# A change to a kernel

A Trainium2 kernel in raw Bass. Each change is traced through the code before it is run; then its result is given, and at the end why.

## The inputs

From the reference program:

~~~python
D_MODEL = 1024
BATCH = 1
SEQ = 512
DEPTH = 2
N_MEM = 256
N_MIXERS = 2
N_A = (DEPTH + 1) // 2
N_B = DEPTH // 2
MIX_WIDTH = D_MODEL
MEM_HEADS = 4
MEM_HEAD_DIM = MIX_WIDTH // 4 // MEM_HEADS
MEM_WIDTH = MEM_HEADS * MEM_HEAD_DIM
MIXER_WIDTH = MIX_WIDTH - MEM_WIDTH
GLA_HEADS = 4
GLA_DV = MIXER_WIDTH // GLA_HEADS
GLA_DK = GLA_DV // 2
GLA_HK = GLA_HEADS * GLA_DK
GLA_GATE_RANK = 16
GLA_GATE_TAU = 16.0
GLA_CHUNK = 64
GLA_IN = 2 * GLA_HK + MIXER_WIDTH + GLA_GATE_RANK + MEM_WIDTH + MIX_WIDTH
DIL_GROUPS = ((128, 1), (512, 4), (2048, 16))
DIL_HEADS = 6
DIL_HEAD_DIM = MIXER_WIDTH // DIL_HEADS
DIL_IN = len(DIL_GROUPS) * 3 * MIXER_WIDTH + MEM_WIDTH + MIX_WIDTH
ROPE_THETA = 500000.0
ROPE_DIM = DIL_HEAD_DIM // 4
NORM_EPS = 1e-6
CTX_LEN = 256
GRID_W = 64
HG_WIDTH = D_MODEL // 2
HG_DIM = 128
HG_HEADS = HG_WIDTH // HG_DIM
CHUNK = 64
DA_WIDTH = D_MODEL // 4
DA_HEADS = 4
DA_V = DA_WIDTH // DA_HEADS
DA_QK = DA_V // 2
Q_BLOCK = 128
FT_GROUPS = 4
def setup_inputs(seed=0):
    out = dict(first_inputs(seed))
    for name, value in second_inputs(seed + 1).items():
        if name != "x":
            out[name + "_2"] = value
    return out
def setup_inputs(seed=0):
    import zlib
    import numpy as np
    out = dict(_drawn_inputs(seed))
    spreads = {}
    factors = {'mem_norm_w': 8.0,
     'norm_w': 2.813,
     'b_gate': 2.694,
     'gla_norm_w': 5.505,
     'norm_g_2': 3.02,
     'hg_lb_logits_2': 8.0,
     'hg_onorm_2': 8.0,
     'da_subln_2': 8.0}
    for name, (base, spread) in spreads.items():
        noise = np.random.default_rng([zlib.crc32(name.encode()), seed]).standard_normal(out[name].shape)
        drawn = base * np.exp(spread * noise) if base else spread * noise
        out[name] = __import__('jax').numpy.asarray(drawn.astype(out[name].dtype))
    for name, factor in factors.items():
        out[name] = (out[name] * factor).astype(out[name].dtype)
    return out
~~~

## The kernel

This version passes the check below. Parts that the changes do not touch are left out, as marked.

~~~python
import math
import itertools
from collections import Counter
from contextlib import ExitStack
import numpy as np
import concourse.bass as bass
from concourse import mybir
F32 = mybir.dt.float32
F32R = mybir.dt.float32r
BF16 = mybir.dt.bfloat16
U16 = mybir.dt.uint16
U32 = mybir.dt.uint32
# ... lines 13 to 97 left out
        self.steps, self.count = [], Counter()
    def add(self, kind, *key):
        self.count[kind] += 1
        self.steps.append((kind, self.count[kind], key))
        return self.count[kind]
class Ring:
    def __init__(self, *aps):
        self.aps, self.until, self.busy, self.i = list(aps), [() for _ in aps], [False] * len(aps), 0
# ... lines 106 to 116 left out
        self.until[j], self.busy[j] = points, False
# ... lines 118 to 120 left out
    def wait_ge(self, name, value):
        if self.met.get(name, 0) < value:
            self.met[name] = value
            self.o.wait_ge(self.sems(name), value)
# ... lines 125 to 171 left out
        self.slot, self.view, self.ready, self.until, self.loads = slot, view, ready, until, loads
class Proj:
    def __init__(self, out, pairs, need, until, copies, free, beside=None):
        self.beside = beside
        self.out, self.pairs, self.need, self.until, self.copies, self.free = out, pairs, need, until, copies, free
# ... lines 177 to 181 left out
        self.banks, self.until, self.hn = (0, 1, 2, 3), (), None
# ... lines 183 to 186 left out
        self.state, self.q_ready, self.steps, self.lv, self.am, self.slots = {}, {}, [], {}, {}, {}
        self.cum, self.kt, self.dec, self.begun = {}, {}, {}, False
def build(nc, A, out, dump=None):
    with ExitStack() as ctx:
        made = {}
        def sem(name):
            if name not in made:
                made[name] = ctx.enter_context(nc.semaphore("s_" + name))
            return made[name]
        PS = ctx.enter_context(nc.psum_tensor("PS", [128, 8, 512], F32))[:, :, :]
# ... lines 197 to 204 left out
        BMOD = sb("BMOD", 96)
        MOD = sb("MOD", 2 * 96)
        MISC = sb("MISC", 128)
        STAT = sb("STAT", 64 * 8)
        X = sb("X", 4096)
        XC = sb("XC", 2048)
# ... lines 211 to 240 left out
        CV = MISC[:, 64:80].rearrange("p (k c) -> p k c", c=2)
# ... lines 242 to 253 left out
        bank = lambda b: PS[:, b, :]
# ... lines 255 to 258 left out
        P = Plan()
        wslots = {i: WR[:, 4096 * i:4096 * (i + 1)] for i in range(2)}
        wslots.update({f"q{i}": WR[:, 1024 * i:4096] for i in range(4)})
        wuntil, wloads, wturn = {i: () for i in wslots}, Counter(), [0]
        quarters = [f"q{i}" for i in range(4)]
# ... lines 264 to 266 left out
        def join_slot():
            wuntil[0] = tuple({x: 1 for q in quarters for x in wuntil[q]})
# ... lines 269 to 271 left out
        def load(src, kt, n, slot=None):
            if slot is None:
                slot = wturn[0] % 2
                wturn[0] += 1
            src = src if isinstance(src, list) else [(0, n, src)]
            v = wslots[slot][:, 0:kt * n].rearrange("p (k n) -> p k n", k=kt)
            loads = [(v[:, :, lo:lo + w], a if kt == 0 else a.rearrange("(k p) n -> p k n", p=128)) for lo, w, a in src]
            wloads[slot] += 16 * len(loads)
            c = Chunk(slot, v, (f"w{slot}", wloads[slot]), wuntil[slot], loads)
            P.add("load", c)
            return c
# ... lines 283 to 289 left out
        def proj(out_, pairs, chunk, need, until, copies, free=(), beside=None):
# ... lines 291 to 297 left out
            for eng, *_ in copies:
                count = copies_a if eng == "a" else copies_d
# ... lines 300 to 307 left out
        def tok(act_k, i, chunk, c0, n, ring, need, dst, eng, scale=None, free=(), K=8):
# ... lines 309 to 313 left out
        def feat(act_k, lo, hi, chunk, c0, m, ring, need, dst, eng, scale=None, free=(), K=8):
# ... lines 315 to 341 left out
        def dump_now(name, ap):
            if dump is not None:
                fence()
                P.add("dump", dump(name, ap), ap, P.count["fence"])
# ... lines 346 to 356 left out
        for l in range(2):
            w = load(A["w_memkv"][l], 8, 512)
# ... lines 359 to 399 left out
        def gate_job(wcols, ring, need, slots=(None,)):
            n = 512 // len(slots)
            ws = [load(wcols(0, n), 8, n, slots[0])]
            for c in range(1024 // n):
                if c + 1 < 1024 // n:
                    ws.append(load(wcols((c + 1) * n, n), 8, n, slots[(c + 1) % len(slots)]))
                for i in range(4):
                    j, bk, until = ring.take()
                    for p in proj(bk[:, 0:n], [(hk(k)[:, 128 * i:128 * i + 128], ws[c].view[:, k, :]) for k in range(8)], ws[c], need, until,
# ... lines 409 to 411 left out
                    ring.done(j, *p.done)
# ... lines 413 to 415 left out
        def project_out(BRv, nb, tiles, gain, extra, W, copies, finish, need=None, r=None, between=None):
# ... lines 417 to 433 left out
            got = turned(tiles[0])
            for i in tiles:
                points, got = got, turned(i + 1) if i + 1 in tiles else None
                ps, bs = [], []
                for c, w in enumerate(W):
                    b = 4 + (2 * i + c) % 4
                    steps = proj(bank(b), [(src(k)[:, 128 * i:128 * i + 128], w.view[:, k, :]) for k in range(8)], w, points,
                                 out_until.get(b, ()), copies(i, c, bank(b)))
# ... lines 442 to 449 left out
        turn_counts, out_until = Counter(), {}
        def add_x(i, c, bk):
            o = X3[:, i, 512 * c:512 * c + 512]
            return [("d", o, bk, "add")]
        def out_weights(wout):
            return [load(wout[:, 512 * c:512 * c + 512], 8, 512) for c in range(2)]
# ... lines 456 to 481 stand in the diff
        BR1 = ar.get(4096).rearrange("p (i n) -> p i n", i=4)
        QM1 = ar.get(1024).rearrange("p (f n) -> p f n", f=2)
        qkf = ar.get(8 * 512).rearrange("p (f n) -> p f n", f=8)
        VG = ar.get(4 * 768).rearrange("p (i n) -> p i n", i=4)
        LGA = ar.get(4 * 512).rearrange("p (f n) -> p f n", f=4)
        R64, CAUSAL, MODH = ar.get(512), ar.get(64).bitcast(U32), ar.get(128)
# ... lines 488 to 494 left out
        n = P.count["fence"]
# ... lines 496 to 498 left out
        mods = modulation(0, MODH, 7, [1, 0, 1, 0] + [1] * 8, 4)
        th = norms([Norm(X3[:, i, :], [HT3], 128 * i, vec("norm"), None, [("x", 16)]) for i in range(4)])
        r = banks(0, 1, 2, 3, 4, 5, 6)
        for b_ in range(4):
            r.until[b_] = (("norm_m", 2 * P.count["norm2"]),)
        wa = A["w_in_a"][0]
        for j in range(2):
            w = load(wa[:, 384 * j:384 * j + 384], 8, 384, j)
            next(mods)
            for h in range(4):
                feat(hk, 0, 512, w, 96 * h, 96, r, th, qkf[0:96, 4 * j + h, :], eng_of(h), 96.0 ** -0.5 if j == 0 else None)
                if h:
                    next(mods)
            next(mods)
        w = load(wa[:, 1536:1808], 8, 272, 0)
        next(mods)
        gl_ready = feat(hk, 0, 512, w, 0, 16, r, th, GL[0:16, :], "d").done
        for f in range(2):
            feat(hk, 0, 512, w, 16 + 128 * f, 128, r, th, QM1[:, f, :], eng_of(f))
            next(mods)
# ... lines 519 to 522 left out
        next(mods)
        next(mods)
        for c0, n in ((768, 512), (1280, 256)):
            w = load(wa[:, c0:c0 + n], 8, n, 1 if n == 512 else 0)
            if n == 512:
                next(mods)
            for i in range(4):
                tok(hk, i, w, 0, n, r, th, VG[:, i, c0 - 768:c0 - 768 + n], eng_of(i))
                if n == 512:
                    next(mods)
# ... lines 533 to 581 left out
        gla_ends, updates = {}, [0]
        split_slot()
        grings = [banks(0), banks(1), banks(2, 3), banks(4, 5)]
        gates = gate_job(lambda lo, n: wa[:, 1808 + lo:1808 + lo + n], banks(6), th, ["q0", "q2"])
# ... lines 586 to 588 left out
        for _ in with_some(with_some(rounds(lanes), gates, 0.55), mods, 1.2):
            pass
        for _ in itertools.chain(gates, mods):
# ... lines 592 to 608 left out
        def rec_bufs(K, V, nt, nd, mask, early, late, products, weights, decays):
            TT = 128 * nt
            def own(get):
                return dict(SP=[Ring(get(nt * V)) for _ in range(nd)], QH=[Ring(get(TT)) for _ in range(nd)], DEC=[Ring(decays.pop()) for _ in range(nd)])
            both = dict(KH=Ring(early(TT)), KT=[Ring(early(K * nt)) for _ in range(nd)], mask_need=mask)
            first = own(early)
            both.update(X=Ring(*[late(7 * 256) for _ in range(3)]), M=Ring(*[late(1024) for _ in range(2)], *products), A=Ring(*weights))
            second = own(late)
            both.update(mask=[late(256) for _ in range(nd)])
            return [dict(both, **first), dict(both, **second)]
        def prepare(H, before=None):
            K, V, nt, b = H.K, H.V, H.nt, H.b
            for d, (k, lg, rev, order) in enumerate(H.dirs):
# ... lines 622 to 625 left out
                jd, dec, dec_until = b["DEC"][d].take()
                H.kt[d], H.dec[d] = kt, dec
                H.state[d] = dict(sp=sp[0:K, 0:nt * V].rearrange("p (i n) -> p i n", n=V), until=sp_until, at={})
                H.slots[d] = (jt, js, jq, jd)
# ... lines 630 to 635 left out
                got = []
                for a in range(0, nt, 4):
# ... lines 638 to 641 left out
                    got.append(("hp_v", m))
                    yield
                b["KH"].done(jk, ("hp_t", m))
                H.state[d]["kt_ready"] = got[-1]
# ... lines 646 to 648 left out
            for g0 in range(0, len(H.steps), per):
# ... lines 650 to 654 left out
                for s_, (a, d) in enumerate(some):
# ... lines 656 to 658 left out
                    H.state[d]["last"] = ("hp_u", m)
                    b["KT"][d].done(H.slots[d][0], ("hp_g", n))
                    b["DEC"][d].done(H.slots[d][3], ("hp_u", m))
# ... lines 662 to 708 left out
        def output_end(H, i, n, j, bk):
            m = P.add("hoe", H, i, bk, n)
            H.out.done(j, ("hoe", m))
        def recur(H):
            late = None
            nd = len(H.dirs)
            for u in range(len(H.units)):
                i, d = H.units[u]
                if u + 1 < len(H.units):
                    levels_weigh(H, u + 1)
                if u + 2 < len(H.units):
                    levels_begin(H, u + 2)
                yield
                if u + 1 < len(H.units):
# ... lines 723 to 733 stand in the diff
            output_end(H, *late)
            for d in range(nd):
                H.b["SP"][d].done(H.slots[d][1], ("ho", late[1]))
                H.b["QH"][d].done(H.slots[d][2], ("ho", late[1]))
        def scale_cols(cols, l, j, gc):
            for who in range(2):
# ... lines 740 to 753 left out
        P.add("ld", "dm", DM, A["k_const"][:, CW["dil"][0]:CW["dil"][1]], P.count["fence"], ())
        normed = [("norm_m", 2 * P.count["norm2"])]
# ... lines 756 to 762 left out
        oring.until[0] = out_until[7]
# ... lines 764 to 766 left out
        def head_project(h):
# ... lines 768 to 770 left out
            for s_ in range(3):
                w = load([(128 * gg, 128, wb[:, 2304 * gg + 768 * s_ + 128 * h:2304 * gg + 768 * s_ + 128 * h + 128])
                          for gg in range(3)], 8, 384)
                for i in range(4):
# ... lines 775 to 778 left out
                    steps = proj(bk[:, 0:384], [(hk(k)[:, 128 * i:128 * i + 128], w.view[:, k, :]) for k in range(8)], w, ths[i], until,
# ... lines 780 to 855 left out
        w = load(wb[:, 6912:7168], 8, 256)
# ... lines 857 to 860 left out
        tring.until[1], oring.until[0] = r.until
        thc = [norm_end(v) for v in ctx_norms]
        sall_until[0] = (("norm_m", 2 * P.count["norm2"]),)
# ... lines 864 to 876 left out
        P.add("ld", "fw", FW, A["final_norm_w"].rearrange("(o n) -> o n", o=1).broadcast_to([128, 1024]), P.count["fence"], ())
# ... lines 878 to 893 left out
        def residual_rows(GV, cl, dgs, l, j, gc, ring):
            for who in range(2):
                n = P.add("rr_c", cl[:, 8 * who:8 * who + 8], modcol(l, j, who), gc)
                for half in range(2):
                    m = P.add("rg", cl[:, 8 * who + 4 * half:8 * who + 4 * half + 4], dgs[half], n)
                yield
                for half in range(2):
                    j_, bk, until = ring.take()
                    eng = eng_of(half)
                    P.add("rr", GV[:, who, 512 * half:512 * half + 512], dgs[half], m - 1 + half, bk, until, eng)
                    rr_counts[eng] += 1
                    ring.done(j_, ("rr_" + eng, rr_counts[eng]))
            yield
        rr_counts = Counter()
        def add_normed(y, i, GV, need, junk):
# ... lines 909 to 915 stand in the diff
        def attention_stage(l, tiles, QKT, DV, BR, PAs, PTds, SQ, fill):
            def product(a):
                P.add("df_o", a)
                if a.h == 3:
                    P.add("df_q", a, SQ)
            jobs = []
            for i in tiles:
                for h in range(4):
                    a = Att()
                    a.i, a.h, a.l = i, h, l
                    a.spans, a.k0, a.nk = ([(0, 512), (512, 768)], 0, 6) if i < 4 else ([(512, 768)], 4, 2)
# ... lines 927 to 950 left out
        for l in range(2):
            both = l == 0
            nt = 6 if both else 4
# ... lines 954 to 968 left out
            w = load(w2[:, 2560:3072], 8, 512)
# ... lines 970 to 989 left out
            w = load(w2[:, 3072:3584], 8, 512)
            n, need = P.count["fence"], (("norm_s", P.count["norm2"]),)
            P.add("ld", "spill", XSP[:, 0:4096], X, n, need)
            spilled[0] += 16
            if both:
                P.add("ld", "spill", XSP[:, 4096:6144], XC, n, need)
# ... lines 996 to 1005 left out
            for who, (n, name, tiles0, off) in enumerate(((T, "k_dft", 0, 0), (TC, "k_dftc", 4, 512))):
                if who and not both:
# ... lines 1008 to 1011 left out
                for c in range(2):
                    v = k3(tabs[c].view, kt)
# ... lines 1014 to 1026 left out
            n, ar.at = P.count["fence"], base
            sets = []
            for b_ in range(2):
                def get(n, b_=b_):
                    if b_:
                        return X[:, 768 * n:768 * n + 768] if n < 5 else XC[:, 768 * (n - 5):768 * (n - 4)]
                    return EX[:, 768 * n:768 * n + 768] if n < 5 else ar.get(768)
                t6 = [get(n) for n in range(7)]
                sets.append((t6[0], t6[1:3], t6[3:5], t6[5].rearrange("p (i n) -> p i n", i=6), t6[6].rearrange("p (i n) -> p i n", i=6)))
            w1, third = wslots[1], ar.get(768)
            sets.append((w1[:, 0:768], [w1[:, 768 * j:768 * j + 768] for j in (1, 2)], [w1[:, 768 * j:768 * j + 768] for j in (3, 4)],
                         third.rearrange("p (i n) -> p i n", i=6), BR[:, :, 384:512]))
            set_until = [(), (("spill", spilled[0]),), ()]
            early, beside = Arena(at=early_at), Arena(at=ar.at, size=early_at)
            def late(cols):
# ... lines 1042 to 1047 stand in the diff
            hpair, hturn, hout = Ring(pair(0), pair(2)), banks(4, 6) if both else banks(4, 6, 7), banks(5)
            heads = []
            for h in range(4):
                QF, KF, LG, VH, GH = sets[h % 3]
                H = Head(128, 128, 6, QF, [(KF[0], LG[0], 0, [4, 5, 0, 1, 2, 3]), (KF[1], LG[1], 1, [5, 4, 3, 2, 1, 0])],
                         [VH[:, i, :] for i in range(6)], list(range(nt)), hb[h % 2], hpair, hturn if h else prr, hout)
# ... lines 1054 to 1058 left out
            def project(h, prep=iter(()), prr=prr, slots=None, both=both, l=l, sets=sets, heads=heads, th=th, set_until=set_until):
                QF, KF, LG, VH, GH = sets[h % 3]
                H = heads[h]
                free = set_until[h % 3]
                ws = [early_w[h]] if h in early_w else []
                def weights(n):
                    while len(ws) <= min(n, 4):
                        ws.append(load(pieces(h)[len(ws)], 8, 128, slots(h)[len(ws)]))
                    return ws[n] if n < 5 else None
                if slots is None:
                    w = load([(128 * j, 128, a) for j, a in enumerate(pieces(h)[:3])], 8, 384)
                    ws += [Chunk(w.slot, w.view[:, :, 128 * j:128 * j + 128], w.ready, w.until, ()) for j in range(3)]
                else:
                    weights(1)
                if not both:
                    P.add("qzero", QF[:, 512:768], free)
                qn = 768 if both else 512
                def one(n, sp1, o, got):
                    lo, hi = sp1
                    j, bk, until = prr.take()
                    w = weights(n)
                    for p in proj(bk[:, 0:hi - lo], [(w.view[:, k, :], hk(k)[:, lo:hi]) for k in range(8)], w, th, until,
                                  [("a", o[:, lo:hi], bk[:, 0:hi - lo], None)], free):
                        if hi - lo == 512:
                            yield
                    prr.done(j, *p.done)
                    got += p.done
                    if slots:
                        weights(n + 2)
                    yield
                zs, qs = [], []
                for d in range(2):
                    for sp1 in spans:
                        yield from one(d, sp1, LG[d], zs)
                for sp1 in spans if both else spans[:1]:
                    yield from one(2, sp1, QF, qs)
                for d in range(2):
                    P.add("hg", LG[d], KF[d], zs[2 * d + 1], free)
                nq = P.add("hq", QF[:, 0:qn], qs[-1])
                n = P.count["hg"]
                yield
                for d in range(2):
                    P.add("hg2", LG[d], KF[d], LOW[:, d, l, h:h + 1], ONEM[:, d, l, h:h + 1], n - 1 + d)
                if slots is None:
                    w = load([(128 * j, 128, a) for j, a in enumerate(pieces(h)[3:])], 8, 256)
                    ws += [Chunk(w.slot, w.view[:, :, 128 * j:128 * j + 128], w.ready, w.until, ()) for j in range(2)]
                yield
                for d in range(2):
                    P.add("hl", LG[d], n - 1 + d)
                H.need += [("hl", P.count["hl"]), ("hg_k", n), ("hq", nq)] + ([] if both else [("qzero", P.count["qzero"])])
                for i in range(6):
                    j, bk, until = prr.take()
                    v, g = weights(3), weights(4)
                    x = lambda w, i=i: [(hk(k)[:, 128 * i:128 * i + 128], w.view[:, k, :]) for k in range(8)]
                    cv, cg = (("a", o[:, i, :], bk[:, 128 * a:128 * a + 128], None) for a, o in enumerate((VH, GH)))
                    if i < nt:
                        p = proj_now(bk[:, 0:128], x(v) + x(g), v, [g.ready, *th], until, [cv, cg], free, bk[:, 128:256])
                        wuntil[g.slot] = wuntil[v.slot]
# ... lines 1117 to 1123 left out
                if slots and h < 3:
                    early_w[h + 1] = load(pieces(h + 1)[0], 8, 128, slots(h + 1)[0])
                H.vneed += [p.done[-1]]
                P.add("hv", GH[:, 0:nt, :], p.done[-1])
                H.gneed = ("hv", P.count["hv"])
                yield from prep
            def main(h, heads=heads, set_until=set_until):
                yield from recur(heads[h])
                set_until[h % 3] = (("hoe", P.count["hoe"]), ("ho", P.count["ho"]), ("hl_p", P.count["hl2"]), ("hl_q", P.count["hl2"]))
            filling = itertools.chain(project(0), prepare(heads[0]), project(1))
            due = [0]
            def fill(i, filling=filling, due=due, l=l):
                due[0] += FILL[l][i < 4]
# ... lines 1137 to 1139 left out
            attention_stage(l, [4, 5, 0, 1, 2, 3] if both else [0, 1, 2, 3], QKT, DV, BR, PAs, PTds, SQ, fill)
            for _ in filling:
                pass
            fence()
            for d in range(2):
                P.add("ld", "mask", hb[0]["mask"][d].bitcast(U16), A["k_mask"][:, 512 * d:512 * d + 512], P.count["fence"], ())
# ... lines 1146 to 1169 stand in the diff
            n = P.count["fence"]
            P.add("ld", "spill", X, XSP[:, 0:4096], n, (("spill", spilled[0]),))
            spilled[0] += 16
            if both:
                P.add("ld", "spill", XC, XSP[:, 4096:6144], n, ())
                spilled[0] += 16
            xneed = [("spill", spilled[0])]
            TT = 128 * nt
# ... lines 1178 to 1196 left out
            def after_y(i, ps, bs, GV=GV, rows=rows, xneed=xneed, SQs=SQs, TMs=TMs, items=items, hn=hn, tmps=tmps, HH=HH, cols=cols, cneed=cneed, l=l):
                next(rows, None)
                gneed = [("rr_a", rr_counts["a"]), ("rr_d", rr_counts["d"])]
                n = P.add("rs", [bank(b) for b in bs], [p.n for p in ps], SQs, TMs, xt(i), GV[:, 0 if i < 4 else 1, :], [*gneed, *xneed])
# ... lines 1201 to 1217 left out
            fspans = [(0, 512), (512, 768)] if both else [(0, 512)]
            staged, conv = {}, {}
            def stage_w(kind, b):
                if kind == "up":
                    staged["up"] = load([(0, 256, wi[:, 256 * b:256 * b + 256]), (256, 256, wi[:, FF + 256 * b:FF + 256 * b + 256])], 8, 512, 0)
                else:
                    staged["down"] = load(wo[256 * b:256 * b + 256, :], 2, 1024, 1)
            def convert(kind, b, c):
                w = staged[kind]
                src = w.view[:, 2 * c:2 * c + 2, :] if kind == "up" else w.view[:, :, 512 * c:512 * c + 512]
# ... lines 1228 to 1230 left out
                if c == (3 if kind == "up" else 1):
                    wuntil[w.slot] = (("cv_d", n),)
# ... lines 1233 to 1241 left out
            drn = banks(6, 7) if both else banks(4, 5, 6, 7)
            ufree = {b_: [*tr.until[b_], *(("norm_m", 2 * items[-1].n),)] if b_ < 2 else [("norm_m", 2 * items[-1].n)] if b_ < 4 else list(out_until[b_]) for b_ in range(6)}
            for b_, j in zip((6, 7) if both else (4, 5, 6, 7), range(4)):
                drn.until[j] = out_until[b_]
# ... lines 1246 to 1285 left out
            for kind, b, c in sched:
# ... lines 1287 to 1308 left out
                elif c == 0:
# ... lines 1310 to 1315 left out
                    def ending(halves=halves, b=b, ja=ja, ac=ac, an=an, done={}, nu=tuple(x for b_ in (2, 3) for x in ufree[b_]), both=both, nt=nt, down=down,
                               Yf=Yf, GF=GF, fneed=fneed, yat=yat, JUNK=JUNK, hn1=hn1, cols=cols, cneed=cneed, ths=ths):
                        for i in range(nt + 3):
# ... lines 1319 to 1321 left out
                            if 1 <= i <= nt:
                                done[i - 1] = add_normed(Yf[:, i - 1, :], i - 1, GF, [*fneed, ("dn_d", yat[i - 1, 0]), ("dn_d", yat[i - 1, 1])], JUNK)
                                if not both:
                                    P.add("store", i - 1, done[i - 1])
                            if both and 2 <= i <= nt + 1:
# ... lines 1327 to 1330 left out
                            if both and i >= 3:
# ... lines 1332 to 1336 left out
                    if not both:
                        for _ in follow:
                            pass
                    if both:
# ... lines 1341 to 1344 left out
        def pe_program(e):
            mm = lambda o, l, r, start, stop: e.o.matmul(o, l, r, start=start, stop=stop, skip_group_check=True)
# ... lines 1347 to 1350 left out
            def group(o, pairs):
                for i, (l, r) in enumerate(pairs):
                    m = mm(o, l, r, i == 0, i == len(pairs) - 1)
                return m
            def setup(n):
                e.wait_ge("const", CONST_N)
                turn(bank(0), [VR[0:VTOT, :], BR_[0:96, :], GR[0:4, 0:96], GR[0:5, 128:256]]).then_inc(sem("set_pe"))
# ... lines 1358 to 1360 left out
            def norm2(n, v):
                for hf in range(2):
# ... lines 1363 to 1367 left out
                    turn(bank(v.banks[(u - 1) % len(v.banks)]), [hn[:, 128 * (4 * hf + k):128 * (4 * hf + k + 1)] for k in range(4)]).then_inc(sem("norm_t"))
            def pj0(n, p):
                e.wait_all(p.need)
                e.wait_all(p.until)
                half = len(p.pairs) // 2
                for k in range(half):
                    mm(p.out, *p.pairs[k], k == 0, False)
            def pj1(n, p):
                half = len(p.pairs) // 2
                out, first = (p.out, 0) if p.beside is None else (p.beside, half)
                for k in range(half, len(p.pairs)):
                    m = mm(out, *p.pairs[k], k == first, k == len(p.pairs) - 1)
                m.then_inc(sem("pj"))
            def ma_s(n, m):
                e.wait_all(m.s_until)
                mm(m.s[:, 0:256], m.q, m.k, True, True).then_inc(sem("ma_s"))
# ... lines 1384 to 1386 left out
                turn(m.tb, [m.p[:, 128 * j:128 * j + 128] for j in range(2)]).then_inc(sem("ma_t"))
            def ma_o(n, m):
                e.wait_ge("ma_c", n)
                e.wait_all(m.ob_until)
                group(m.ob[:, 0:64], [(m.t[:, 128 * j:128 * j + 128], m.v[j]) for j in range(2)]).then_inc(sem("ma_o"))
            def turn_(n, t):
# ... lines 1393 to 1405 stand in the diff
                e.o.transpose(t, half, ident).then_inc(sem("mod_t"))
            def gl(n, h, bk, until, ready):
                e.wait_all(until)
                e.wait_all(ready)
                e.wait_ge("wgu", 16)
                mm(bk, WGU[0:16, 96 * h:96 * h + 96], GL[0:16, :], True, True).then_inc(sem("gl_p"))
# ... lines 1412 to 1415 left out
            def hp4(n, H, some, bk, until):
                e.wait_all(H.vneed)
                e.wait_all(until)
                for j, (a, d) in enumerate(some):
                    i = H.dirs[d][3][a]
                    e.wait_ge(*H.state[d]["kt_ready"])
                    m = mm(bk[0:H.K, H.V * j:H.V * j + H.V], H.kt[d][:, H.K * i:H.K * i + H.K], H.v[i], True, True)
                m.then_inc(sem("hp_g"))
            def hl3(n, H, i, d, L, until):
# ... lines 1425 to 1428 left out
                for t in range(2):
                    for l in range(1, 7):
                        for hf in range(2):
                            x = x3[:, l, 128 * t + 64 * hf:128 * t + 64 * hf + 64]
                            mm(L["S"][64 * hf:64 * hf + 64, t, 64 * (l - 1):64 * l], x, x, True, True)
                    for hf in range(2):
                        c = slice(128 * (i + t) + 64 * hf, 128 * (i + t) + 64 * hf + 64)
                        mm(L["S"][64 * hf:64 * hf + 64, t, 384:448], k[:, c], H.q[:, c], True, True)
                    m = mm(L["S"][:, t, 448:512], x3[:, 0, 128 * t:128 * t + 128], x3[:, 0, 128 * t + 64 * (not rev):128 * t + 64 * (not rev) + 64], True, True)
                m.then_inc(sem("hl_m"))
            def ho(n, H, i, bk, until):
# ... lines 1440 to 1443 left out
                for t in range(2):
                    for d, (_, M, _, Am, _) in enumerate(H.am[i]):
                        for lo in (0, 64):
                            mm(o(t, lo, lo + 64), Am[lo:lo + 64, 64 * t:64 * t + 64], H.v[i + t][lo:lo + 64, :], t + d == 0, False)
                for t in range(2):
                    for d in range(len(H.dirs)):
                        if i + t in H.state[d]["at"]:
                            e.wait_ge(*H.state[d]["at"][i + t])
                            e.wait_ge(*H.q_ready[d][1])
                            mm(o(t, 0, 128), H.q_ready[d][0][0:H.K, 128 * (i + t):128 * (i + t) + 128], H.state[d]["sp"][:, i + t, :], False, False)
                for t in range(2):
                    for d, (_, M, _, Am, _) in enumerate(H.am[i]):
                        lo = 64 * H.dirs[d][2]
                        m = mm(o(t, 64 - lo, 128 - lo), M[:, 512 * t + 448:512 * t + 512], H.v[i + t], False, True)
# ... lines 1458 to 1462 left out
            def g4(n, g, bk, until):
# ... lines 1464 to 1466 left out
                for i in range(4):
                    for hf in range(2):
                        c = slice(128 * i + 64 * hf, 128 * i + 64 * hf + 64)
                        m = mm(bk[64 * hf:64 * hf + 64, 64 * i:64 * i + 64], g.k[:, c], g.q[:, c], True, True)
                m.then_inc(sem("g_s"))
            def g5(n, g, to, until, u):
                e.wait_ge(*g.turned)
                e.wait_all(until)
                for c, o in to.items():
                    lo = 64 * (c % 2)
                    m = mm(o, g.KT[lo:lo + 64, 96 * (c // 2):96 * (c // 2) + 96], g.v[c], True, True)
                m.then_inc(sem("g_p"))
            def g6(n, g, i, bk, until):
# ... lines 1480 to 1483 left out
                for t in range(2):
                    for lo in (0, 64):
                        mm(o(t, lo), g.A[lo:lo + 64, i + t, :], g.v[2 * (i + t) + lo // 64], t == 0, False)
                for t in range(2):
                    for lo in (0, 64):
                        c = 2 * (i + t) + lo // 64
                        if c:
                            m = mm(o(t, lo), g.q[:, 64 * c:64 * c + 64], g.SP[:, c, :], False, True)
# ... lines 1492 to 1510 left out
            def rr(n, gv, dg, g, bk, until, eng):
                e.wait_ge("rr_g", g)
                e.wait_all(until)
                mm(bk, ones, dg, True, True).then_inc(sem("rr_p"))
# ... lines 1515 to 1528 left out
            def df_o(n, a):
                e.wait_ge("df_c", n)
                group(bank(5)[:, 256:320], [(a.t[:, 128 * j:128 * j + 128], a.v[j]) for j in range(a.nk)]).then_inc(sem("df_o"))
            def up(n, o, c, HH, ubank, spans, need, normed):
                e.wait_all(need)
                for sp_, (lo, hi) in enumerate(spans):
                    e.wait_all(normed[sp_] if len(spans) == 2 else normed[1])
# ... lines 1536 to 1556 left out
        def act_program(e):
            def rstd(st, n, count, name, v):
                e.wait_ge(name, v)
                e.activation(st[:, n:2 * n], st[:, 0:n], ACT.Ln, scale=1.0 / count, bias=eps).then_inc(sem(name))
# ... lines 1561 to 1588 left out
            def pj1(n, p):
                for eng, to, bk, scale in p.copies:
                    if eng == "a":
                        e.wait_ge("pj", p.n)
                        e.wait_all(p.free)
                        e.activation(to, bk, ACT.Copy, scale=1.0 if scale is None else scale).then_inc(sem("pj_a"))
# ... lines 1595 to 1627 left out
            def hp3(n, H, d, a, b, kh, kt, bk, until, kt_until, ready):
                K = H.K
# ... lines 1630 to 1752 left out
        def dve_program(e):
            tt, ts, stt, copy = e.o.tensor_tensor, e.o.tensor_scalar, e.o.scalar_tensor_tensor, e.o.tensor_copy
            def setup(n):
# ... lines 1756 to 1758 left out
                copy(BMOD, bk[:, 128:224]).then_inc(sem("set_d"))
# ... lines 1760 to 1804 left out
            def norm2(n, v):
                for hf in range(2):
                    u = 2 * n - 1 + hf
                    ks = slice(4 * hf, 4 * hf + 4)
                    to = k3(v.tmps[hf]) if v.split else v.outs[0][:, ks, v.col:v.col + 128]
                    gb = v.g[:, ks].unsqueeze(2).broadcast_to([128, 4, 128])
# ... lines 1811 to 1814 left out
                    tt(to, k3(bank(v.banks[(u - 1) % len(v.banks)])), gb, ALU.mult).then_inc(sem("norm_m"))
                    if v.b is not None:
                        bb = v.b[:, ks].unsqueeze(2).broadcast_to([128, 4, 128])
                        e.wait_ge("norm_m", u)
                        tt(to, to, bb, ALU.add).then_inc(sem("norm_b"))
                if v.split:
                    for hf in range(2):
                        ks = slice(4 * hf, 4 * hf + 4)
                        hi, lo = (o[:, ks, v.col:v.col + 128] for o in v.outs)
                        e.wait_ge("norm_h", v.los - 1 + hf)
                        tt(lo, k3(v.tmps[hf]), hi.bitcast(F32), ALU.subtract).then_inc(sem("norm_l"))
            def pj1(n, p):
                for eng, to, bk, scale in p.copies:
                    if eng == "d":
# ... lines 1829 to 1832 left out
                        elif scale is None:
# ... lines 1834 to 1859 left out
            def turn_(n, t):
                if t.eng == "d":
                    e.wait_ge("turn_p", n)
                    for to, bk, scale in t.copies:
                        c = copy(to, bk) if scale is None else ts(to, bk, scale, None, ALU.mult)
                    c.then_inc(sem("turn_d"))
            def mod_0(n, bk, until):
                e.wait_all(until)
                e.o.memset(bk, 0.0).then_inc(sem("mod_0"))
            def mod_h(n, half, bk):
# ... lines 1870 to 1880 stand in the diff
                ts(z, bk, NBG[:, h:h + 1], None, ALU.add).then_inc(sem("gl_z"))
                e.wait_ge("gl_a", 3 * n)
                ts(z, z, 0.0, 1.0 / 16.0, ALU.min, ALU.mult).then_inc(sem("gl_m"))
                e.wait_ge("gl_m", n)
                stt(z, m, -1.0 / 16.0, z, ALU.mult, ALU.add).then_inc(sem("gl_l"))
            def hp1(n, H, d, kh, kh_until, dec, dec_until, qh, qh_until):
# ... lines 1887 to 1895 left out
                tt(kh.rearrange("p (i n) -> p i n", n=128), end.broadcast_to([K, nt, 128]), b3, ALU.subtract).then_inc(sem("hp_s"))
# ... lines 1897 to 1910 left out
            def hl1(n, H, i, d, xb, until):
                k, lg, rev, order = H.dirs[d]
                K = H.K
# ... lines 1914 to 1917 left out
                for l in range(7):
# ... lines 1919 to 1922 left out
                    s = tt(v(x3[:, l, :])[:, :, 0 if rev else 1, :], b4[:, :, 0 if rev else 1, :], ref.broadcast_to([K, 128 // h, h]), ALU.subtract)
# ... lines 1924 to 1932 left out
            def hl4(n, H, d, L, M, m_until, Am, a_until):
                rev = H.dirs[d][2]
                mk = H.b["mask"][rev].bitcast(BF16).unsqueeze(1).broadcast_to([128, 2, 512])
# ... lines 1936 to 1938 left out
                tt(M.rearrange("p (t n) -> p t n", t=2), L["S"], mk, ALU.mult).then_inc(sem("hl_z"))
# ... lines 1940 to 1956 left out
            def g2(n, g):
# ... lines 1958 to 1961 left out
                tt(c8(g.lg), c8(g.k), c8(g.E)[:, :, 63:64].broadcast_to([96, 8, 64]), ALU.mult).then_inc(sem("g_o"))
            def g4(n, g, bk, until):
                e.wait_ge("g_s", n)
                e.wait_all(g.until)
                e.o.copy_predicated(g.A, CAUSAL.unsqueeze(1).broadcast_to([128, 4, 64]), bk[:, 0:256].rearrange("p (i n) -> p i n", i=4)).then_inc(sem("g_a"))
            def g5(n, g, to, until, u):
                e.wait_ge("g_p", n)
                c0 = min(to)
                if c0:
                    e.wait_ge(*g.at[c0 - 1])
                for c, r in to.items():
                    if c == 0:
                        copy(g.SP[:, 1, :], r).then_inc(sem("g_u"))
                    else:
                        e.wait_ge("g_u", u + c - c0)
# ... lines 1977 to 2008 left out
            def da_x(n, a):
# ... lines 2010 to 2014 left out
                for gg in range(3):
                    c0, wd = 128 * offs[gg], 128 * a.ns[gg]
                    stt(a.p[:, c0:c0 + wd], sall[:, gg, 0:wd], 128.0 ** -0.5, DM[:, ends[gg] - wd:ends[gg]], ALU.mult, ALU.add).then_inc(sem("da_k"))
# ... lines 2018 to 2042 left out
            def rg(n, cl, dg, c):
                e.wait_ge("rr_c", c)
                e.wait_ge("rr_p", n - 2)
                tt(k3(dg), ident.unsqueeze(1).broadcast_to([128, 4, 128]), cl.unsqueeze(2).broadcast_to([128, 4, 128]), ALU.mult).then_inc(sem("rr_g"))
# ... lines 2047 to 2087 left out
            def df_o(n, a):
                e.wait_ge("df_o", n)
                copy(a.o, bank(5)[:, 256:320]).then_inc(sem("df_y"))
# ... lines 2091 to 2134 left out
        def pool_program(e):
# ... lines 2136 to 2142 left out
            def hl1(n, H, i, d, xb, until):
                k, lg, rev, order = H.dirs[d]
                K = H.K
# ... lines 2146 to 2171 left out
        def sp_program(e):
# ... lines 2173 to 2178 left out
            def load(n, c):
                e.wait_all(c.until)
                for to, src in c.loads:
                    e.o.dma_start(to, src).then_inc(sem(c.ready[0]), 16)
# ... lines 2183 to 2192 left out
            def stored(n):
                e.wait_ge("out", 64)
                e.wait_ge("dump", 16 * P.count["dump"])
# ... lines 2196 to 2221 left out
        for engine, wrap, program in ((nc.tensor, Queue, pe_program), (nc.scalar, ActQueue, act_program),
                                      (nc.vector, Queue, dve_program), (nc.gpsimd, Queue, pool_program), (nc.sync, Queue, sp_program)):
# ... lines 2224 to 2236 left out
    arrays, A = {}, {}
# ... lines 2238 to 2240 left out
        A[name] = nc.dram_tensor(f"in_{name}", a.shape, _mybir.dt.from_np(a.dtype), kind="ExternalInput").ap()
    for name, a in zip(("k_const", "k_dft", "k_dftc", "k_mask", "k_gla"), shape_tables()):
        arrays[name] = a
        A[name] = nc.dram_tensor(name, a.shape, _mybir.dt.from_np(a.dtype), kind="ExternalInput").ap()
# ... lines 2245 to 2248 left out
~~~

## The check

Each version is built for the chip and then run in the instruction-level simulator with its race detector on. The run must end, and the outputs must be finite and agree with the reference within bounds. A version can fail by a data race, a semaphore race, a deadlock, NaN or inf, wrong values, a read of memory that it has not written, or a refusal by the build. The simulator fills memory that was never written with NaN and refuses most reads of bytes that still belong to an earlier tile.

## Change 1, to the kernel above

~~~diff
--- before.py
+++ after.py
@@ -456,26 +456,27 @@
         def gates_applied(BRv):
             ns = [P.add("ga", BRv[:, i, :], G3[:, i, :]) for i in range(4)]
             return {i: ("ga_d", n) for i, n in enumerate(ns)}
-        def modulation(l, half, b, slots, ahead=0, until=()):
+        def modulation(l, half, b, slots, ahead=0, until=(), width=512):
             bk = bank(b)[:, 0:128]
             P.add("mod_0", bk, until)
+            count = 6144 // width
             def chunk(c):
-                return load(A["w_mod_2"][l][:, 512 * c:512 * c + 512], 8, 512, slots[c])
+                return load(A["w_mod_2"][l][:, width * c:width * c + width], 8, width, slots[c])
             w = chunk(0)
             yield
-            for c in range(12):
-                n = P.add("mod_m", w, bk)
+            for c in range(count):
+                n = P.add("mod_m", w, bk, P.count["mod_0"], width)
                 wuntil[w.slot] = (("mod_m", n),)
-                if ahead <= c < 11:
+                if ahead <= c < count - 1:
                     w = chunk(c + 1)
                 yield
                 P.add("mod_h", half, bk)
                 yield
                 P.add("mod_t", half, bank(b)[:, 128:256])
                 yield
-                P.add("mod_d", l, c, bank(b)[:, 128:256])
-                yield
-                if c < min(ahead, 11):
+                P.add("mod_d", l, c, bank(b)[:, 128:256], width)
+                yield
+                if c < min(ahead, count - 1):
                     w = chunk(c + 1)
                 yield
         ar = Arena(at=first_base)
@@ -723,11 +724,10 @@
                     levels_multiply(H, u + 1)
                 yield
                 levels_reduce(H, u)
-                if late:
-                    output_end(H, *late)
-                    late = None
                 yield
                 if d == nd - 1:
+                    if late:
+                        output_end(H, *late)
                     late = output(H, i)
                 yield
             yield
@@ -909,7 +909,7 @@
             return "an_x", P.add("an", y, xt(i), GV[:, 0 if i < 4 else 1, :], need, junk)
         arp = con("arope").rearrange("p (c i a n) -> p c i a n", c=2, i=4, a=2)
         cs64 = con("cs64")
-        RATE, FILL, MODS = ((0.7, 0.7, 0.7, 1), (0.7, 0.7, 0.7, 1)), ((0.4, 0.75), (0, 0.9)), (0, 0, 1.4, 1.4)
+        RATE, FILL, MODS = ((0.7, 0.7, 0.7, 1), (0.7, 0.7, 0.7, 1)), ((0.4, 0.75), (0, 0.9)), (1.2, 1.2, 1.2, 1.2)
         PROJECTS = (0.7, 0.7, 0, 0), (0.9, 0.9, 0, 0)
         xneed = [("xc", 16)]
         spilled = [0]
@@ -1042,6 +1042,9 @@
                 return (beside if beside.at + cols <= early_at else early).get(cols)
             hb = rec_bufs(128, 128, 6, 2, ("mask", 32 * (l + 1)), early.get, late, [HNB],
                           [X[:, 3840:3968], X[:, 3968:4096], XC[:, 1664:1792], XC[:, 1792:1920]], [XC[:, 1920 + 8 * j:1928 + 8 * j] for j in range(4)])
+            for b_ in hb:
+                for ring in b_["DEC"]:
+                    ring.until[0] = set_until[1]
             SQ = AR[:, early.at - 256:early.at]
             spans = [(0, 512), (512, 768)]
             prr, early_w = banks(6, 7), {}
@@ -1146,24 +1149,19 @@
             levels_first(heads[0])
             split_slot()
             set_until[2] = wuntil[1]
-            by_quarter = lambda h: [quarters[(5 * h + j) % 4] for j in range(5)]
+            by_quarter = lambda h: [quarters[(5 * h + j) % 2] for j in range(5)]
             early_w.clear()
             early_w[2] = load(pieces(2)[0], 8, 128, by_quarter(2)[0])
             preps = [prepare(heads[h + 1], heads[h]) for h in range(3)] + [iter(())]
             projects = [project(h, prr=hturn, slots=by_quarter) for h in (2, 3)] + [iter(())] * 2
-            mods = iter(())
+            mods = modulation(1, XC[:, 1536:1664], 7, ["q2"] * 24, 24, width=256) if both else iter(())
             for h in range(4):
-                if h == 2:
-                    join_slot()
-                    if both:
-                        mods = modulation(1, XC[:, 1536:1664], 7, [0] * 12, 12)
-                if h == 3:
-                    wuntil[1] = set_until[2]
                 together(with_some(with_some(main(h), mods, MODS[h]), projects[h], PROJECTS[l][h]), preps[h], RATE[l][h], 1)
                 for _ in projects[h]:
                     pass
             for _ in mods:
                 pass
+            join_slot()
             wuntil[1] = set_until[2]
             W = out_weights(A["w_out_2"][l])
             fence()
@@ -1393,13 +1391,15 @@
                 e.wait_all(t.need)
                 e.wait_all(t.until)
                 turn(t.bk, t.ins).then_inc(sem("turn_p"))
-            def mod_m(n, w, bk):
+            def mod_m(n, w, bk, zero, width):
                 e.wait_ge(*w.ready)
-                e.wait_ge("mod_0", (n + 11) // 12)
+                e.wait_ge("mod_0", zero)
                 e.wait_ge("mod_d", n - 1)
-                for k in range(8):
+                ks = width // 64
+                for k in range(ks):
                     for j in range(4):
-                        m = mm(bk[32 * j:32 * j + 2, :], CV[:, k, :], w.view[:, k, 128 * j:128 * j + 128], k == 0, k == 7)
+                        kj, c0 = (k, 128 * j) if width == 512 else (k + 4 * (j // 2), 128 * (j % 2))
+                        m = mm(bk[32 * j:32 * j + 2, :], CV[:, kj, :], w.view[:, kj, c0:c0 + 128], k == 0, k == ks - 1)
                 m.then_inc(sem("mod_m"))
             def mod_t(n, half, t):
                 e.wait_ge("mod_h", n)
@@ -1870,11 +1870,18 @@
                 e.wait_ge("mod_m", n)
                 e.wait_ge("mod_t", n - 1)
                 copy(half, bk).then_inc(sem("mod_h"))
-            def mod_d(n, l, c, t):
-                o = MOD[:, 96 * l + 8 * c:96 * l + 8 * c + 8].rearrange("p (j c) -> p j c", c=2)
-                bb = BMOD[:, 48 * l + 4 * c:48 * l + 4 * c + 4].unsqueeze(2).broadcast_to([128, 4, 2])
+            def mod_d(n, l, c, t, width):
+                w = width // 128
+                o = MOD[:, 96 * l + 2 * w * c:96 * l + 2 * w * c + 2 * w].rearrange("p (j c) -> p j c", c=2)
+                bb = BMOD[:, 48 * l + w * c:48 * l + w * c + w].unsqueeze(2).broadcast_to([128, w, 2])
+                t4 = t.rearrange("p (j e) -> p j e", j=4)[:, :, 0:2]
                 e.wait_ge("mod_t", n)
-                tt(o, t.rearrange("p (j e) -> p j e", j=4)[:, :, 0:2], bb, ALU.add).then_inc(sem("mod_d"))
+                if width == 256:
+                    tt(o, t4[:, 0:2], bb, ALU.add).then_inc(sem("mod_e"))
+                    e.wait_ge("mod_e", c + 1)
+                    tt(o, t4[:, 2:4], o, ALU.add).then_inc(sem("mod_d"))
+                else:
+                    tt(o, t4, bb, ALU.add).then_inc(sem("mod_d"))
             def gl(n, h, bk, until, ready):
                 z, m = LGA[0:96, h, :], TMP[0:96, 0, :]
                 e.wait_ge("gl_p", n)
~~~

### Trace

1. The hunks in order.
 - `modulation`: gains `width`, `count = 6144 // width`, and passes a zero count and the width to `mod_m` and the width to `mod_d`.
 - `recur`: `output_end` of the previous output moves to just before the next `output`.
 - `MODS`: the rates become 1.2 for every head.
 - `rec_bufs`: each `DEC` ring's first `until` becomes `set_until[1]`, the spill point.
 - Head loop: `by_quarter` alternates over q0 and q1; modulation uses 24 chunks of 256 in q2 on bank 7, from head 0; `join_slot` moves behind the loop.
 - `mod_m`: 256-wide chunks split the K sum between column groups.
 - `mod_d`: two adds with a new semaphore `mod_e`.

2. Chunk count and slot size. With width 256, `count` is 24, and `["q2"] * 24` has 24 entries. `load(..., 8, 256, "q2")` takes 2048 columns of `WR[:, 2048:4096]`, an exact fit. It overlaps q3, but the new `by_quarter` yields only q0 and q1, each 1024 columns (0:1024 and 1024:2048). Weights of the two kinds do not overlap. With `ahead` 24, chunk c+1 is loaded after `mod_d` of c, for c up to 22, and its `until` is `mod_m` of c through `wuntil[w.slot]`. One slot is enough for the modulation.

3. Does the split K sum add up? For width 256, `ks` is 4. j=0,1 take kj 0..3 at columns 0 and 128; j=2,3 take kj 4..7 at the same columns. Each j writes partitions 32j and 32j+1, a quadrant of its own, with start at k=0. The Trainium skill's PSUM page states that the written bits are cleared per bank and quadrant, so the interleaved groups keep their sums. For width 512, kj is k, c0 is 128j and `ks` is 8, as before.

4. `mod_d`: `o` is 4 columns at `96*l + 4*c`; c=0 gives 96..99 and c=23 gives 188..191, inside 192. The bias is `BMOD[48+2c : 48+2c+2]`. The first add takes one PSUM input and one SBUF input; the second takes `t4[:, 2:4]` and `o`, again one of each, so the limit of one PSUM input holds. The read of `o` after its write is held by `e.wait_ge("mod_e", c + 1)`; only this modulation increments `mod_e`, so c+1 is exact. `zero` is `P.count["mod_0"]` after the `mod_0` of that modulation has been added: 1 for the first, 2 for the second. The first was drained by `itertools.chain(gates, mods)`.

5. Is `half`, `XC[:, 1536:1664]`, free at head 0? The sets use XC 0:1536 and the decays and weights begin at 1664. The pending reader is the spill of XC to DRAM. The new `ring.until[0] = set_until[1]` makes the decay's producer wait for the spill through `dec_until`; heads[0] is prepared inside `filling`, which is drained before `fence()`. The exact wait lines are left out, but the route is plain, and it is also what protects the decays in XC 1920 onward.

6. Bank 7: with `both`, `hturn` is `banks(4, 6)`, `hout` is bank 5 and `hpair` is 0 to 3. The ring `banks(6, 7)` serves projects 0 and 1 and head 0's turns, all drained in `filling` before the fence. Bank 7 has no rival in the loop on the printed lines.

7. `recur`: when d == nd-1, the old `late` gets its `hoe` before `output(H, i)` takes bank 5 again, so `H.out.done` precedes the next take. The last `late` is ended after the loop. No output is lost or doubled.

8. The quarters under `project(2)`. `by_quarter(2)` was quarters[10..14 % 4] = q2, q3, q0, q1, q2. It is now indices 10..14 % 2 = q0, q1, q0, q1, q0. Pieces 0 and 2 therefore share q0, at distance two. `weights(1)` leaves pieces 0 (the early load) and 1 in q0 and q1.

9. Is piece 0 finished when piece 2 is loaded? The loop is `for sp1 in spans: yield from one(d, sp1, LG[d], zs)` with `spans = [(0, 512), (512, 768)]`, so `one(0, ...)` runs twice. The first trip, span (0, 512): `w = weights(0)` is piece 0 in q0, its `proj` is planned, and then `if slots: weights(n + 2)` runs with n=0. `len(ws)` is 2, so the while loop loads piece 2 with `slots(2)[2]`, which is q0. Its chunk takes `wuntil["q0"]` as it stands then. The second trip, span (512, 768), has not been planned yet.

10. The second trip: `weights(0)` returns `ws[0]`, whose view is q0 columns 0:1024, and the matmul reads `w.view[:, k, :]` there. Its wait is on the ready value of piece 0, already met. On the sync queue, `load` does `e.wait_all(c.until)` and then `dma_start` into the same columns. Whatever `proj` stores in `wuntil` (those lines are left out), the tuple was captured when only span 0 had been counted, so nothing holds the DMA until span 1's matmuls finish. Nor does span 1 wait for the DMA. Write and read of q0 are unordered.

11. Does anything else order them? `Chunk` receives `wuntil[slot]` by value, so a later reassignment cannot reach the load already planned. The need and bank waits of span 1 concern `th` and the ring, not the load. Formerly piece 2 went to q0 while piece 0 sat in q2, so the same lookahead was harmless.

12. It recurs. For n=1, span 0 loads piece 3 into q1 while span 1 still reads piece 1. For n=2 with `both`, piece 4 goes into q0 after span 0 of piece 2. Head 3 starts at index 15, q1, and has the same collisions. `project(2)` starts with head 0 of layer 0, so this is on the plan of every run. The values pieces 3 and 4 give later are in separate slots (q1, q0), so the v/g loop itself is sound.

13. Weighing. The modulation arithmetic, its slot, bank 7, the decays and the output order close. The fault is the two-slot rotation against a lookahead of two with two spans per piece: a weight DMA overwrites a quarter that the tensor engine still has to read, with no semaphore between. It is certain in the plan. The wait values can be met, so no hang is expected; the new weights would also give wrong values, but the race detector should meet the unordered access first. The forecast is a data race in q0 during the projection of head 2.

Verdict before the run: it fails with a data race (chance of passing: 4 in 100).

### Result

The version failed with a data race.

~~~text
RaceCondition: Single-core race (core 0)
READ(WR_58) without proper synchronization with prior op WRITE(WR_58) that updates s_wq0 to 64, but this READ only waited on s_wq0 >= 48. The prior op is SDMA packets on HWDGE queue of SP (qSPDynamicHW) engines 0,1,2,3,4,5,6,7,8,9,10,11,12,13,14,15 (#133 on engine 0).
Prior Instruction I-23104 :  SP DMACopy wait:S[s_pj]>=196 out=[dt.float32@WR_58_set:[[8192, 128], [128, 8], [1, 128]]] in=[dt.float32@in_w_in_2_set+256:[[3584, 128], [458752, 8], [1, 128]]] queue=qSPDynamicHW mode=Copy oob_is_err=True cce_op=AluOpType.bypass single_packet=False ant_dge_precooked=True  update:S[s_wq0]+=16
Current Instruction I-4357 :  PE Matmult wait:S[s_pj_a]>=165 out=[dt.float32@PS_set+2048:[[4096, 128], [1, 256]]] in=[dt.float32@HT_57_set+512:[[6144, 128], [1, 256]], dt.float32@WR_58_set:[[8192, 128], [1, 128]]] start_tensor_calc=True stop_tensor_calc=False tile_size=(128, 128) tile_position=(0, 0) 
~~~

## Trying a fix

Steps 9 and 10 found this. The prior op is piece 2's DMA, held by s_pj>=196 and raising s_wq0 to 64; the current Matmult, columns 512 to 768 of piece 0, knows only s_wq0 >= 48. The lookahead must follow each piece's last span, including those of step 12.

~~~diff
--- before.py
+++ after.py
@@ -1087,5 +1087,5 @@
                     prr.done(j, *p.done)
                     got += p.done
-                    if slots:
+                    if slots and hi == (qn if n == 2 else 768):
                         weights(n + 2)
                     yield
~~~

Each load into a reused quarter is now planned after both spans of the piece it replaces, so its captured wait covers them. For n=2 the last end is qn, 768 or 512, so piece 4 is still loaded in layer 1. Waits point only to earlier steps, so no new deadlock is expected. The remaining risk is a second fault in bank 7, XC 1536:1664 or left-out waits on the modulation count. Chance of passing: 84 in 100.

The patched version passed the check.

The run confirms that planning the lookahead after a piece's last span removes the reported race, and no second fault appeared; the patched version was not run on a chip. The patch cures the fault. It gives up the overlap of that prefetch with the last span and takes back no part of the change. That the captured wait covers both spans rests on the left-out lines of `proj`.

## Why change 1 failed

A load planned by `weights(n + 2)` keeps the `wuntil` of that moment, so it may be planned only after the last use of what it overwrites. Before the change, `% 4` gave pieces 0 and 2 of head 2 different quarters, q2 and q0. The rule comes from the message and the code.

The fault is real on a chip too: the Trainium skill's architecture page says engines synchronize only through semaphores and calls unsynced access to the same memory a real hazard; weights could be overwritten before they are read.

The trace in hindsight. The forecast before the first run was right, and steps 9 and 10 decided it.

Step 5 rested partly on left-out wait lines, and step 10 on the unseen `wuntil` update of `proj`, as each said; `s_pj>=196` agrees with step 10. Step 12's further collisions (pieces 3 and 4, and head 3) were not reported separately; the new condition on `hi` covers them too. The patched version leaves the changed modulation, bank 7, `DEC` and `output_end` lines as they were, and it passed, so the simulator raised nothing on the subjects of steps 2 to 7.

To carry over. When a change cuts the number of weight slots in a rotation, compare the new reuse distance with the prefetch distance, and check that the prefetch is planned after the last use of the piece it overwrites, not after the first of several spans.
